# A change to a kernel

A Trainium2 kernel in Tile. Each change is traced through the code before it is run; then its result is given, and at the end why.

## The reference

~~~python
import numpy as np
def setup_inputs():
    batch, seq, dim = 16, 512, 1024
    num_loras = 8
    return {
        "x": np.random.randn(batch, seq, dim).astype(np.float32),
        "router_weights": np.random.randn(dim, num_loras).astype(np.float32),
    }
def reference(x: np.ndarray, router_weights: np.ndarray) -> np.ndarray:
    logits = np.matmul(x, router_weights)
    exp_logits = np.exp(logits - np.max(logits, axis=-1, keepdims=True))
    return (exp_logits / np.sum(exp_logits, axis=-1, keepdims=True)).astype(np.float32)
import numpy as _np_drawn
_drawn = setup_inputs
def setup_inputs():
    _np_drawn.random.seed(160462276)
    return _drawn()
~~~

## The kernel

This version passes the check below.

~~~python
from contextlib import ExitStack
import concourse.bass as bass
import concourse.tile as tile
from concourse import bass_utils, mybir
from concourse.masks import make_identity
from concourse._compat import with_exitstack
@with_exitstack
def kernel_body(
    ctx: ExitStack,
    tc: tile.TileContext,
    x: bass.AP,
    router_weights: bass.AP,
    out: bass.AP,
):
    nc = tc.nc
    P = 128
    B, S, D = x.shape
    D2, N = router_weights.shape
    assert D2 == D
    M = B * S
    KO = D // P
    J = M // P
    x_rows = x.rearrange("b s d -> (b s) d").rearrange("(p j) d -> p j d", p=P)
    out_rows = out.rearrange("b s n -> (b s) n").rearrange("(p j) n -> p j n", p=P)
    fp32 = mybir.dt.float32
    bf16 = mybir.dt.bfloat16
    Exp = mybir.ActivationFunctionType.Exp
    X = mybir.AxisListType.X
    ALU = mybir.AluOpType
    LOADS = [1, 1, 2] + [4] * 14 + [2, 1, 1]
    GROUPS = [8] * 7 + [4, 2, 1, 1]
    assert sum(LOADS) == J and sum(GROUPS) == J
    STORES = {6: (0, 56), len(GROUPS) - 1: (56, J)}
    const = ctx.enter_context(tc.tile_pool(name="const", bufs=1))
    xpool = ctx.enter_context(tc.tile_pool(name="x", bufs=1))
    xtp = ctx.enter_context(tc.tile_pool(name="xT", bufs=4))
    sm = ctx.enter_context(tc.tile_pool(name="sm", bufs=2))
    psum_t = ctx.enter_context(tc.tile_pool(name="psum_t", bufs=4, space=bass.MemoryType.PSUM))
    psum_l = ctx.enter_context(tc.tile_pool(name="psum_l", bufs=3, space=bass.MemoryType.PSUM))
    x_of = []
    with tc.manual_schedule():
        identity = const.tile([P, P], bf16)
        w_f32 = const.tile([P, KO, N], fp32)
        w_bf = const.tile([P, KO, N], bf16)
        outv = const.tile([P, J, N], fp32)
        nc.sync.dma_start(
            out=w_f32[:],
            in_=router_weights.rearrange("(ko ki) n -> ki ko n", ki=P),
        )
        j0 = 0
        for i, r in enumerate(LOADS):
            xb = xpool.tile([P, r, D], bf16, name=f"x_{i}", tag=f"x_{i}")
            nc.gpsimd.dma_start(out=xb[:], in_=x_rows[:, j0:j0 + r, :])
            x_of += [(xb, k) for k in range(r)]
            j0 += r
            if i == 0:
                make_identity(nc, identity)
        nc.vector.tensor_copy(out=w_bf[:], in_=w_f32[:])
        group_of = [(g, k) for g, n in enumerate(GROUPS) for k in range(n)]
        first = [sum(GROUPS[:g]) for g in range(len(GROUPS))]
        logits = {}
        pend = None
        def project(j, xT):
            g, k = group_of[j]
            if k == 0:
                logits[g] = psum_l.tile([P, GROUPS[g], N], fp32, name="lg")
            for ko in range(KO):
                nc.tensor.matmul(
                    logits[g][:, k, :],
                    lhsT=xT[:, ko, :],
                    rhs=w_bf[:, ko, :],
                    start=(ko == 0),
                    stop=(ko == KO - 1),
                )
            if k == GROUPS[g] - 1:
                softmax(g)
        def softmax(g):
            n, a = GROUPS[g], first[g]
            lg = logits.pop(g)
            mx = sm.tile([P, n, 1], fp32, name="mx")
            nc.vector.reduce_max(mx[:, :, 0], lg[:], axis=X)
            ex = sm.tile([P, n, N], fp32, name="ex")
            nc.vector.tensor_tensor(
                out=ex[:], in0=lg[:], in1=mx[:].broadcast_to([P, n, N]), op=ALU.subtract
            )
            ev = sm.tile([P, n, N], fp32, name="ev")
            nc.scalar.activation(ev[:], ex[:], func=Exp)
            ssum = sm.tile([P, n, 1], fp32, name="ssum")
            nc.vector.reduce_sum(ssum[:, :, 0], ev[:], axis=X)
            inv = sm.tile([P, n, 1], fp32, name="inv")
            nc.vector.reciprocal(inv[:], ssum[:])
            nc.vector.tensor_tensor(
                out=outv[:, a:a + n, :], in0=ev[:], in1=inv[:].broadcast_to([P, n, N]), op=ALU.mult
            )
            if g in STORES:
                lo, hi = STORES[g]
                nc.sync.dma_start(out=out_rows[:, lo:hi, :], in_=outv[:, lo:hi, :])
        for j in range(J):
            xb, k = x_of[j]
            pt = psum_t.tile([P, KO, P], bf16, name="pt")
            for ko in range(KO):
                nc.tensor.transpose(pt[:, ko, :], xb[:, k, ko * P:(ko + 1) * P], identity[:])
            xT = xtp.tile([P, KO, P], bf16, name="xT")
            nc.vector.tensor_copy(out=xT[:], in_=pt[:])
            if pend is not None:
                project(*pend)
            pend = (j, xT)
        project(*pend)
_INS = ['x', 'router_weights']
_OUTS = [((16, 512, 8), 'float32')]
def kernel(**inputs):
    import numpy as _np
    import concourse.bacc as _bacc
    import concourse.tile as _tile
    from concourse import mybir as _mybir
    from concourse.bass_utils import run_bass_kernel_spmd as _run
    nc = _bacc.Bacc("TRN2", target_bir_lowering=False, num_devices=1)
    arrays, args = {}, []
    for name in _INS:
        a = _np.ascontiguousarray(inputs[name])
        if a.dtype.kind in "iu":
            a = a.astype(_np.int64)
        arrays[f"in_{name}_dram"] = a
        args.append(nc.dram_tensor(f"in_{name}_dram", a.shape, _mybir.dt.from_np(a.dtype), kind="ExternalInput").ap())
    for i, (shape, dtype) in enumerate(_OUTS):
        dt = _mybir.dt.from_np(_np.dtype(dtype))
        args.append(nc.dram_tensor(f"out_{i}_dram", shape, dt, kind="ExternalOutput").ap())
    with _tile.TileContext(nc) as tc:
        kernel_body(tc, *args)
    r = _run(nc, [arrays], core_ids=[0])
    got = tuple(r.results[0][f"out_{i}_dram"] for i in range(len(_OUTS)))
    return got[0]
~~~

## The check

Each version is built for the chip and then run in the instruction-level simulator with its race detector on. The run must end, and the outputs must be finite and agree with the reference within bounds. A version can fail by a data race, a semaphore race, a deadlock, NaN or inf, wrong values, a read of memory that it has not written, or a refusal by the build. The simulator fills memory that was never written with NaN and refuses most reads of bytes that still belong to an earlier tile. Tile gives a tile its slot at its first write; tiles of one tag take their slots in the order in which the code first writes them, while other ready work may be reordered; a deadlock over slots is found when the kernel is built.

## Change 1, to the kernel above

~~~diff
--- before.py
+++ after.py
@@ -1,8 +1,8 @@
+import copy
 from contextlib import ExitStack
 import concourse.bass as bass
 import concourse.tile as tile
 from concourse import bass_utils, mybir
-from concourse.masks import make_identity
 from concourse._compat import with_exitstack
 @with_exitstack
 def kernel_body(
@@ -27,85 +27,333 @@
     Exp = mybir.ActivationFunctionType.Exp
     X = mybir.AxisListType.X
     ALU = mybir.AluOpType
-    LOADS = [1, 1, 2] + [4] * 14 + [2, 1, 1]
-    GROUPS = [8] * 7 + [4, 2, 1, 1]
-    assert sum(LOADS) == J and sum(GROUPS) == J
-    STORES = {6: (0, 56), len(GROUPS) - 1: (56, J)}
-    const = ctx.enter_context(tc.tile_pool(name="const", bufs=1))
-    xpool = ctx.enter_context(tc.tile_pool(name="x", bufs=1))
-    xtp = ctx.enter_context(tc.tile_pool(name="xT", bufs=4))
-    sm = ctx.enter_context(tc.tile_pool(name="sm", bufs=2))
-    psum_t = ctx.enter_context(tc.tile_pool(name="psum_t", bufs=4, space=bass.MemoryType.PSUM))
-    psum_l = ctx.enter_context(tc.tile_pool(name="psum_l", bufs=3, space=bass.MemoryType.PSUM))
-    x_of = []
-    with tc.manual_schedule():
-        identity = const.tile([P, P], bf16)
-        w_f32 = const.tile([P, KO, N], fp32)
-        w_bf = const.tile([P, KO, N], bf16)
-        outv = const.tile([P, J, N], fp32)
-        nc.sync.dma_start(
-            out=w_f32[:],
-            in_=router_weights.rearrange("(ko ki) n -> ki ko n", ki=P),
-        )
-        j0 = 0
+    LOADS = [4] * 13 + [2, 2, 2] + [1] * 5
+    PIECES = [4, 2, 2]
+    G = 8
+    TRIPS = 29
+    LOOP_T = 2 * TRIPS
+    ALONE = 3
+    DONE = 56
+    assert sum(LOADS) == J - 1 and sum(PIECES) == KO
+    VN, SN = 5, 3
+    place = [16640]
+    def sb(name, shape, dtype):
+        size = mybir.dt.size(dtype)
+        for n in shape[1:]:
+            size *= n
+        at = place[0]
+        place[0] = -(-(at + size) // 64) * 64
+        return nc.alloc_sbuf_tensor_at(name, shape, dtype, offset=at).ap()
+    def ps(name, shape, dtype):
+        return nc.alloc_psum_tensor(name, shape, dtype).ap()
+    with tc.tile_critical():
+        X_AT = place[0]
+        xa = sb("x_all", [P, J, D], bf16)
+        x_f32 = sb("x_f32", [P, LOADS[0], D], fp32)
+        identity = sb("identity", [P, P], bf16)
+        ident = sb("ident", [P, P], fp32)
+        w8 = sb("w8", [KO, P, N], fp32)
+        w_bf = sb("w_bf", [P, KO, N], bf16)
+        outv = sb("outv", [P, J, N], fp32)
+        filler = sb("filler", [P, 512], bf16)
+        xTv = [sb(f"xTv{i}", [P, VN, P], bf16) for i in range(2)]
+        xTs = [sb(f"xTs{i}", [P, SN, P], bf16) for i in range(2)]
+        xTz = [sb(f"xTz{i}", [P, n, P], bf16) for i, n in enumerate(PIECES)]
+        mx = [sb(f"mx{i}", [P, G, 1], fp32) for i in range(2)]
+        ex = [sb(f"ex{i}", [P, G, N], fp32) for i in range(2)]
+        ev = [sb(f"ev{i}", [P, G, N], fp32) for i in range(2)]
+        ssum = [sb(f"ssum{i}", [P, G, 1], fp32) for i in range(2)]
+        inv = [sb(f"inv{i}", [P, G, 1], fp32) for i in range(2)]
+        low = sb("low", [P, ALONE], fp32)
+        ev3 = sb("ev3", [P, ALONE, N], fp32)
+        sum3 = sb("sum3", [P, ALONE, 1], fp32)
+        inv3 = sb("inv3", [P, ALONE, 1], fp32)
+        LG_AT = 0x2000000
+        lg = ps("lg", [P, 2, G, 64], fp32)
+        ptv = [ps(f"ptv{i}", [P, 8, P], bf16) for i in range(2)]
+        pts = [ps(f"pts{i}", [P, 8, P], bf16) for i in range(2)]
+        spare = ps("spare", [P, 512], fp32)
+        extra = ps("extra", [P, 8, 64], fp32)
+        sem = tc.alloc_semaphore
+        s_f = [sem(f"s_f{i}") for i in range(2)]
+        s_w = sem("s_w")
+        s_ld = [sem(f"s_ld{i}") for i in range(len(LOADS))]
+        s_z = [sem(f"s_z{i}") for i in range(len(PIECES))]
+        s_cast = sem("s_cast")
+        s_id = sem("s_id")
+        s_idb = sem("s_idb")
+        s_fill = sem("s_fill")
+        s_wt = sem("s_wt")
+        s_wb = sem("s_wb")
+        s_xr = sem("s_xr")
+        s_tv = sem("s_tv")
+        s_ts = sem("s_ts")
+        s_cv = [sem(f"s_cv{i}") for i in range(2)]
+        s_cs = [sem(f"s_cs{i}") for i in range(2)]
+        s_zt = [sem(f"s_zt{i}") for i in range(len(PIECES))]
+        s_zc = [sem(f"s_zc{i}") for i in range(len(PIECES))]
+        s_p = sem("s_p")
+        s_ex = sem("s_ex")
+        s_ev = sem("s_ev")
+        s_low = sem("s_low")
+        s_e3 = sem("s_e3")
+        s_out = sem("s_out")
+        s_st = [sem(f"s_st{i}") for i in range(2)]
+        first = [sum(LOADS[:i]) for i in range(len(LOADS))]
+        load_of = [i for i, r in enumerate(LOADS) for _ in range(r)]
+        cols = [sum(PIECES[:i]) for i in range(len(PIECES))]
+        sp = nc.sync
+        for i in range(2):
+            sp.dma_start(
+                out=x_f32[:, 2 * i:2 * i + 2, :], in_=x_rows[:, 2 * i:2 * i + 2, :]
+            ).then_inc(s_f[i], 16)
+        for k in range(LOADS[0]):
+            sp.wait_ge(s_cast, k + 1).then_inc(s_xr, 1)
+        for i in range(1, len(LOADS)):
+            n = min(LOADS[i], LOOP_T + 1 - first[i])
+            if n > 0:
+                sp.wait_ge(s_ld[i], 16).then_inc(s_xr, n)
+        sp.wait_ge(s_z[0], 16)
+        sp.wait_ge(s_out, DONE // G)
+        sp.dma_start(out=out_rows[:, 0:DONE, :], in_=outv[:, 0:DONE, :]).then_inc(s_st[0], 16)
+        sp.wait_ge(s_out, DONE // G + 2)
+        sp.dma_start(out=out_rows[:, DONE:J, :], in_=outv[:, DONE:J, :]).then_inc(s_st[1], 16)
+        for s in s_st:
+            sp.wait_ge(s, 16)
         for i, r in enumerate(LOADS):
-            xb = xpool.tile([P, r, D], bf16, name=f"x_{i}", tag=f"x_{i}")
-            nc.gpsimd.dma_start(out=xb[:], in_=x_rows[:, j0:j0 + r, :])
-            x_of += [(xb, k) for k in range(r)]
-            j0 += r
-            if i == 0:
-                make_identity(nc, identity)
-        nc.vector.tensor_copy(out=w_bf[:], in_=w_f32[:])
-        group_of = [(g, k) for g, n in enumerate(GROUPS) for k in range(n)]
-        first = [sum(GROUPS[:g]) for g in range(len(GROUPS))]
-        logits = {}
-        pend = None
-        def project(j, xT):
-            g, k = group_of[j]
-            if k == 0:
-                logits[g] = psum_l.tile([P, GROUPS[g], N], fp32, name="lg")
-            for ko in range(KO):
-                nc.tensor.matmul(
-                    logits[g][:, k, :],
-                    lhsT=xT[:, ko, :],
-                    rhs=w_bf[:, ko, :],
-                    start=(ko == 0),
-                    stop=(ko == KO - 1),
+            if i:
+                nc.gpsimd.dma_start(
+                    out=xa[:, first[i]:first[i] + r, :], in_=x_rows[:, first[i]:first[i] + r, :]
+                ).then_inc(s_ld[i], 16)
+            if i == 2:
+                nc.gpsimd.memset(ident, 0.0)
+                nc.gpsimd.affine_select(
+                    out=ident, in_=ident, compare_op=ALU.not_equal, fill=1.0, base=0,
+                    pattern=[[-1, P]], channel_multiplier=1,
+                ).then_inc(s_id, 1)
+                nc.gpsimd.memset(filler, 0.5).then_inc(s_fill, 1)
+        for i, n in enumerate(PIECES):
+            c = slice(cols[i] * P, (cols[i] + n) * P)
+            nc.gpsimd.dma_start(out=xa[:, J - 1, c], in_=x_rows[:, J - 1, c]).then_inc(s_z[i], 16)
+        pe = nc.tensor
+        r_x = [pe.alloc_register(f"rx{c}") for c in range(KO)]
+        r_l = pe.alloc_register("rl")
+        for c, r in enumerate(r_x):
+            pe.reg_mov(r, X_AT + D * 2 + c * P * 2 + (P - 1) * 2)
+        pe.reg_mov(r_l, LG_AT)
+        def at(ap, like, r):
+            return mybir.RegisterAccessPattern(
+                ap=ap, dtype=like.dtype, memsetref=like.tensor.name + "_set",
+                regref=r.name, is_regloc_offset=False, reg_ap_offset=r.name,
+                const_ap_offset=0, const_sub_tensor_id=0,
+            )
+        def again(like, **k):
+            return pe.add_instruction(copy.replace(like, name=f"I-{nc.next_id()}", **k))
+        def turn_ap(b, c):
+            return (ptv if c < VN else pts)[b][:, c if c < VN else c - VN, :]
+        def chunk(b, c):
+            return xTv[b][:, c, :] if c < VN else xTs[b][:, c - VN, :]
+        def loop_turn(b):
+            for c in range(KO):
+                if c == 0:
+                    pe.wait_ge(s_xr, 1)
+                t = again(
+                    turn_like,
+                    ins=(turn_like.ins[0], at([[J * D, P], [1, P]], xa, r_x[c])),
+                    outs=(pe.lower_ap(turn_ap(b, c), opt=False),),
                 )
-            if k == GROUPS[g] - 1:
-                softmax(g)
-        def softmax(g):
-            n, a = GROUPS[g], first[g]
-            lg = logits.pop(g)
-            mx = sm.tile([P, n, 1], fp32, name="mx")
-            nc.vector.reduce_max(mx[:, :, 0], lg[:], axis=X)
-            ex = sm.tile([P, n, N], fp32, name="ex")
-            nc.vector.tensor_tensor(
-                out=ex[:], in0=lg[:], in1=mx[:].broadcast_to([P, n, N]), op=ALU.subtract
+                if c == 0:
+                    t.then_inc(s_xr, -1)
+                if c == VN - 1:
+                    t.then_inc(s_tv, 1)
+                if c == KO - 1:
+                    t.then_inc(s_ts, 1)
+            for c in range(KO):
+                pe.reg_add(r_x[c], r_x[c], D * 2)
+        def turn(j):
+            for c in range(KO):
+                t = pe.transpose(turn_ap(j % 2, c), xa[:, j, c * P:(c + 1) * P], identity)
+                if c == VN - 1:
+                    t.then_inc(s_tv, 1)
+                if c == KO - 1:
+                    t.then_inc(s_ts, 1)
+            return t
+        def multiply(b, dst):
+            for c in range(KO):
+                if c == 0:
+                    pe.wait_ge(s_cv[b], 1)
+                if c == VN:
+                    pe.wait_ge(s_cs[b], 1)
+                if dst is None:
+                    m = again(
+                        mult_like,
+                        ins=(
+                            pe.lower_ap(w_bf[:, c, :], opt=False),
+                            pe.lower_ap(chunk(b, c), opt=False, for_matmul_weights=True),
+                        ),
+                        outs=(at([[2 * G * 64, P], [1, N]], lg, r_l),),
+                        start_tensor_calc=(c == 0),
+                        stop_tensor_calc=(c == KO - 1),
+                    )
+                else:
+                    m = pe.matmul(
+                        dst, lhsT=chunk(b, c), rhs=w_bf[:, c, :],
+                        start=(c == 0), stop=(c == KO - 1),
+                    )
+                if c == 0:
+                    m.then_inc(s_cv[b], -1)
+                if c == VN:
+                    m.then_inc(s_cs[b], -1)
+                if c == KO - 1:
+                    m.then_inc(s_p, 1)
+            if dst is None:
+                pe.reg_add(r_l, r_l, 256)
+                pe.reg_alu(r_l, r_l, -4097, ALU.bitwise_and)
+        def fill():
+            return pe.matmul(spare, lhsT=filler[:, 0:P], rhs=filler, start=True, stop=True)
+        w_ps = extra[:, 0:N, 0:KO]
+        pe.wait_ge(s_id, 1)
+        pe.wait_ge(s_w, 16)
+        for n in range(N):
+            t = pe.transpose(w_ps[:, n, :], w8[:, :, n], ident[0:KO, 0:KO])
+        t.then_inc(s_wt, 1)
+        pe.wait_ge(s_fill, 1)
+        mult_like = fill().ins
+        pe.wait_ge(s_idb, 1)
+        pe.wait_ge(s_xr, 1).then_inc(s_xr, -1)
+        turn_like = pe.transpose(turn_ap(0, 0), xa[:, 0, 0:P], identity).ins
+        turn(0)
+        pe.wait_ge(s_wb, 1)
+        with pe.Fori(0, TRIPS):
+            loop_turn(1)
+            multiply(0, None)
+            fill()
+            loop_turn(0)
+            multiply(1, None)
+            fill()
+        def dst_of(j):
+            if j < J - ALONE:
+                return lg[:, (j // G) % 2, j % G, 0:N]
+            return (lg[:, 0, 0, 0:N], extra[:, 0, 0:N], lg[:, 1, G - 1, 0:N])[j - J + ALONE]
+        for j in range(LOOP_T, J - 2):
+            pe.wait_ge(s_ld[load_of[j + 1]], 16)
+            turn(j + 1)
+            multiply(j % 2, dst_of(j))
+        z_bank = [pts[1][:, 0:PIECES[0], :], ptv[1][:, 0:PIECES[1], :], ptv[0][:, 0:PIECES[2], :]]
+        Z_ORDER = (0, 1, 2)
+        def turn_piece(i):
+            pe.wait_ge(s_z[i], 16)
+            for c in range(PIECES[i]):
+                k = (cols[i] + c) * P
+                t = pe.transpose(z_bank[i][:, c, :], xa[:, J - 1, k:k + P], identity)
+            t.then_inc(s_zt[i], 1)
+        turn_piece(0)
+        turn_piece(1)
+        multiply((J - 2) % 2, dst_of(J - 2))
+        turn_piece(2)
+        todo = [(i, c) for i in Z_ORDER for c in range(PIECES[i])]
+        for k, (i, c) in enumerate(todo):
+            if c == 0:
+                pe.wait_ge(s_zc[i], 1)
+            m = pe.matmul(
+                dst_of(J - 1), lhsT=xTz[i][:, c, :], rhs=w_bf[:, cols[i] + c, :],
+                start=(k == 0), stop=(k == KO - 1),
             )
-            ev = sm.tile([P, n, N], fp32, name="ev")
-            nc.scalar.activation(ev[:], ex[:], func=Exp)
-            ssum = sm.tile([P, n, 1], fp32, name="ssum")
-            nc.vector.reduce_sum(ssum[:, :, 0], ev[:], axis=X)
-            inv = sm.tile([P, n, 1], fp32, name="inv")
-            nc.vector.reciprocal(inv[:], ssum[:])
-            nc.vector.tensor_tensor(
-                out=outv[:, a:a + n, :], in0=ev[:], in1=inv[:].broadcast_to([P, n, N]), op=ALU.mult
-            )
-            if g in STORES:
-                lo, hi = STORES[g]
-                nc.sync.dma_start(out=out_rows[:, lo:hi, :], in_=outv[:, lo:hi, :])
-        for j in range(J):
-            xb, k = x_of[j]
-            pt = psum_t.tile([P, KO, P], bf16, name="pt")
-            for ko in range(KO):
-                nc.tensor.transpose(pt[:, ko, :], xb[:, k, ko * P:(ko + 1) * P], identity[:])
-            xT = xtp.tile([P, KO, P], bf16, name="xT")
-            nc.vector.tensor_copy(out=xT[:], in_=pt[:])
-            if pend is not None:
-                project(*pend)
-            pend = (j, xT)
-        project(*pend)
+        m.then_inc(s_p, 1)
+        act = nc.scalar
+        act.dma_start(
+            out=w8, in_=router_weights.rearrange("(ko ki) n -> ko ki n", ko=KO)
+        ).then_inc(s_w, 16)
+        for k in range(LOADS[0]):
+            if k % 2 == 0:
+                act.wait_ge(s_f[k // 2], 16)
+            act.copy(xa[:, k, :], x_f32[:, k, :]).then_inc(s_cast, 1)
+        def power(g, n):
+            act.wait_ge(s_ex, g + 1)
+            act.activation(ev[g % 2][:, 0:n, :], ex[g % 2][:, 0:n, :], func=Exp).then_inc(s_ev, 1)
+        def power_alone(k):
+            act.wait_ge(s_low, k + 1)
+            act.activation(
+                ev3[:, k, :], dst_of(J - ALONE + k), func=Exp, bias=low[:, k:k + 1]
+            ).then_inc(s_e3, 1)
+        def act_copy(j):
+            act.wait_ge(s_ts, j + 1)
+            act.copy(xTs[j % 2], pts[j % 2][:, 0:SN, :]).then_inc(s_cs[j % 2], 1)
+        for j in range(J - 2):
+            act_copy(j)
+            if j >= G and j % G == 1:
+                power(j // G - 1, G)
+        power(DONE // G, J - ALONE - DONE)
+        power_alone(0)
+        act_copy(J - 2)
+        act.wait_ge(s_zt[0], 1)
+        act.copy(xTz[0], z_bank[0]).then_inc(s_zc[0], 1)
+        power_alone(1)
+        power_alone(2)
+        dve = nc.vector
+        dve.wait_ge(s_id, 1)
+        dve.tensor_copy(out=identity, in_=ident).then_inc(s_idb, 1)
+        dve.wait_ge(s_wt, 1)
+        dve.tensor_copy(out=w_bf, in_=w_ps.rearrange("p n ko -> p ko n")).then_inc(s_wb, 1)
+        def dve_copy(j):
+            dve.wait_ge(s_tv, j + 1)
+            dve.tensor_copy(out=xTv[j % 2], in_=ptv[j % 2][:, 0:VN, :]).then_inc(s_cv[j % 2], 1)
+        def group(g, n):
+            b = g % 2
+            rows = lg[:, b, 0:n, 0:N]
+            def peak():
+                dve.wait_ge(s_p, g * G + n)
+                dve.reduce_max(mx[b][:, 0:n, 0], rows, axis=X)
+            def diff():
+                dve.tensor_tensor(
+                    out=ex[b][:, 0:n, :], in0=rows, in1=mx[b][:, 0:n, :].broadcast_to([P, n, N]),
+                    op=ALU.subtract,
+                ).then_inc(s_ex, 1)
+            def total():
+                dve.wait_ge(s_ev, g + 1)
+                dve.reduce_sum(ssum[b][:, 0:n, 0], ev[b][:, 0:n, :], axis=X)
+            def recip():
+                dve.reciprocal(inv[b][:, 0:n, :], ssum[b][:, 0:n, :])
+            def scale():
+                dve.tensor_tensor(
+                    out=outv[:, g * G:g * G + n, :], in0=ev[b][:, 0:n, :],
+                    in1=inv[b][:, 0:n, :].broadcast_to([P, n, N]), op=ALU.mult,
+                ).then_inc(s_out, 1)
+            return [peak, diff, total, recip, scale]
+        def low_alone(k):
+            dve.wait_ge(s_p, J - ALONE + k + 1)
+            dve.reduce_max(
+                low[:, k:k + 1], dst_of(J - ALONE + k), axis=X, negate=True
+            ).then_inc(s_low, 1)
+        def dve_piece(i):
+            dve.wait_ge(s_zt[i], 1)
+            dve.tensor_copy(out=xTz[i], in_=z_bank[i]).then_inc(s_zc[i], 1)
+        later = []
+        for j in range(J - 2):
+            dve_copy(j)
+            if j >= G and j % G == 0:
+                later += group(j // G - 1, G)
+            if later:
+                later.pop(0)()
+        assert not later
+        later = group(DONE // G, J - ALONE - DONE)
+        later.pop(0)()
+        later.pop(0)()
+        low_alone(0)
+        dve_copy(J - 2)
+        later.pop(0)()
+        dve_piece(1)
+        dve_piece(2)
+        low_alone(1)
+        low_alone(2)
+        for f in later:
+            f()
+        dve.wait_ge(s_e3, ALONE)
+        dve.reduce_sum(sum3[:, :, 0], ev3, axis=X)
+        dve.reciprocal(inv3, sum3)
+        dve.tensor_tensor(
+            out=outv[:, J - ALONE:J, :], in0=ev3, in1=inv3.broadcast_to([P, ALONE, N]), op=ALU.mult
+        ).then_inc(s_out, 1)
 _INS = ['x', 'router_weights']
 _OUTS = [((16, 512, 8), 'float32')]
 def kernel(**inputs):
~~~

### Trace

1. The hunks, in order.
- Imports: `copy` is added and `make_identity` is removed.
- Constants: `LOADS` has 21 entries summing to 63; `PIECES` is 4, 2, 2; `TRIPS` is 29; `DONE` is 56.
- The pools are replaced by one `tc.tile_critical()` with hand-placed SBUF tensors from byte 16640, PSUM tensors `lg`, `ptv`, `pts`, `spare`, `extra`, and hand semaphores.
- SP: two fp32 loads, the relay into `s_xr`, two stores.
- GpSimd: casting loads into `xa`, `ident`, `filler`, three pieces of row 63.
- PE: registers `r_x`, `r_l`, weight transposes, a `Fori` loop, a tail for rows 58 to 63.
- ScalarE: `w8` load, casts of rows 0 to 3, copies into `xTs`, exponentials.
- VectorE: `identity`, `w_bf`, copies into `xTv`, softmax steps.
- Removed: every wait that Tile generated, those between instructions of one engine included.

2. Space. PSUM: `lg` is 2·8·64·4 = 4096 bytes, 2 banks; `ptv` 2, `pts` 2, `spare` 1, `extra` 1. That makes 8 of 8 banks. SBUF: `xa` 131072, `x_f32` 16384, the rest about 16 KiB, ending near 177 KiB of 224 KiB. Both fit.

3. Operands. The casting loads are on GpSimd; the SP and ScalarE loads are fp32 to fp32. No GpSimd or DMA operand lies in PSUM. `diff` has one PSUM input, `rows`. The weight transpose takes `w8[:, :, n]` of shape [8, 128] and writes `w_ps[:, n, :]` of shape [128, 8], fp32 to fp32. Nothing here is illegal.

4. Does `s_xr` balance? SP adds 4 for the casts, 48 for loads 1 to 12, 6 for loads 13 to 15, and `min(1, 59 - 58)` = 1 for load 16; load 17 gives 0. The total is 59. PE takes 1 before `turn(0)` and 2·29 = 58 in the loop. The count is cumulative in row order, so the wait for row j passes only after j+1 increments. However, SP's increments are not ordered with PE's `wait_ge(s_xr, 1)` or its `then_inc(s_xr, -1)`: the value seen at row 1 can be 1, 2 or 3. The data stay protected, while a semaphore report remains possible.

5. The loop by hand. Trip 0 turns rows 1 and 2 and multiplies rows 0 and 1. Trip 14 turns 29 and 30, multiplies 28 and 29. Trip 28 turns 57 and 58, multiplies 56 and 57. `r_l` steps by 256 bytes: row 8 is at offset 2048 (bank 1), row 16 reaches 4096 and the mask -4097 returns it to 0. Row 57 is at 57·256 mod 4096 = 2304, bank 1 slot 1, which agrees with `dst_of`. The tail turns 59 to 62 behind `s_ld[17..20]`.

6. The start of `r_x` is `X_AT + D * 2 + c * P * 2 + (P - 1) * 2`, the last element of the chunk, with pattern `[1, P]`. Read forward, chunk 7 of row 1 would run 127 elements into row 2. The lowering of a register-addressed stationary operand is not printed and the Trainium skill does not say, so no finding rests on this.

7. Reuse of the transpose buffers. `turn` of row j+1 overwrites `ptv[(j+1)%2]` and `pts[(j+1)%2]` after `multiply` of row j-1, which waited on `s_cv` and `s_cs` for those copies. `dve_copy(j)` overwrites `xTv[j%2]` after `s_tv >= j+1`, raised by a transpose issued after the matmuls of row j-2; the Trainium skill, "PSUM — Partial Sum Buffer", states that matmuls start and complete in program order. Each `s_cv[b]` moves between 0 and 1 along this chain. These buffers are covered.

8. Bank conflicts on `lg`. `peak` of group 0 waits `s_p >= 8`, when PE moves to bank 1. Row 16 returns to bank 0 behind `dve_copy(16)`, seven copies after `diff` of group 0. Row 61 goes to bank 0 while group 7 is read in bank 1. Row 63 writes bank 1 behind `s_zc[0]`, which ScalarE raises after `power(7, 5)` has passed `s_ex >= 8`. `power_alone(k)` follows `low_alone(k)` through `s_low`. No two engines meet in one bank.

9. Deadlock in the tail? `low_alone(0)` needs `s_p >= 62`, from copies of row 61 that both engines issue earlier. `multiply` of row 62 needs `act_copy(62)`, behind `power_alone(0)`, which needs only `s_low >= 1`. `dve_piece(2)` follows that multiply. `s_out` reaches 7 + 1 + 1 = 9, the value of `DONE // G + 2`. Every wait is met.

10. Neighbours on GpSimd. `nc.gpsimd.memset(ident, 0.0)` is followed at once by `affine_select(out=ident, in_=ident, ...)`, with no increment on the memset and no wait. The Trainium skill, "GPSIMD Engine Reference", says completion gates only what waits on the semaphore and does not hold back the next Pool instruction. Its measured failure concerns partitions written by another core; here each core reads its own 16. The pair has no semaphore edge, but the stated hazard does not settle it. It is the earliest unordered pair.

11. Neighbours on VectorE. `peak` writes `mx[b]` with no `then_inc`, and `diff` reads `mx[b]` with no wait. For groups 0 to 6 one `dve_copy` lies between them, and likewise between `total`, `recip` and `scale`. The Trainium skill, "VectorE: DVE Perf Modes", reports that a same-engine read after write without a semaphore reads stale data, and that one intervening operation removed this in measurement. That softens groups 0 to 6 on the chip, though no semaphore orders them.

12. Four pairs in the tail have no intervening operation. `later.pop(0)()` twice runs `peak` then `diff` of group 7 back to back on `mx[1]`. `for f in later: f()` runs `recip` then `scale` back to back on `inv[1]`. The last three lines write `sum3`, read it in `dve.reciprocal(inv3, sum3)`, and read `inv3` in the final `tensor_tensor`, with a wait only on `s_e3` ahead of them. By the rule cited in step 11 these four pairs are unordered reads after writes in SBUF, on every schedule. The passing version had these dependencies tracked tile by tile; the critical section leaves synchronization to the printed lines, which hold none.

13. Weighing. Space, operands, counts, banks and the wait graph close. Open are the `ident` pair (earliest), the unordered traffic on `s_xr` (possible, data safe), the start of `r_x` (undecided), and the VectorE pairs on `mx`, `ssum`, `inv`, `sum3` and `inv3` (certain in the tail except on `ssum`, possible from group 0). The certain fault ranks first. The forecast is a failure by a data race between instructions of one engine, reported at `ident` or `mx[0]` at the earliest and at `mx[1]` of group 7 at the latest, with a semaphore report on `s_xr` as the next most likely outcome.

Verdict before the run: it fails with a data race (chance of passing: 14 in 100).

### Result

The version failed with a data race.

~~~text
RaceCondition: Single-core race (core 0)
READ(ident_60) without proper synchronization with prior op WRITE(ident_60) which is Pool instruction #7, but this READ is only synchronized with Pool instructions through #4.
Prior Instruction I-117 :  PL Memset out=[dt.float32@ident_60_set:[[128, 128], [1, 128]]] mode=Const constant=0 
Current Instruction I-118 :  PL TensorScalarAffineSelect out=[dt.float32@ident_60_set:[[128, 128], [1, 128]]] in=[R[Pool_val_1065353216_119], dt.float32@ident_60_set:[[128, 128], [1, 128]]] base=0 pattern=[[-1, 128]] channel_multiplier=1 compare_op=AluOpType.not_equal fill_value=nan  update:S[s_id]++1
~~~

## Trying a fix

Step 10 found it: the prior WRITE, Pool #7, is I-117, the memset of `ident`; the READ is I-118, `affine_select`, synchronized only through #4. A repair must make the second wait for the first. Steps 11 and 12 name the same slip on VectorE, mended too.

~~~diff
--- before.py
+++ after.py
@@ -100,4 +100,6 @@
         s_out = sem("s_out")
         s_st = [sem(f"s_st{i}") for i in range(2)]
+        s_zero = sem("s_zero")
+        s_v = sem("s_v")
         first = [sum(LOADS[:i]) for i in range(len(LOADS))]
         load_of = [i for i, r in enumerate(LOADS) for _ in range(r)]
@@ -127,5 +129,6 @@
                 ).then_inc(s_ld[i], 16)
             if i == 2:
-                nc.gpsimd.memset(ident, 0.0)
+                nc.gpsimd.memset(ident, 0.0).then_inc(s_zero, 1)
+                nc.gpsimd.wait_ge(s_zero, 1)
                 nc.gpsimd.affine_select(
                     out=ident, in_=ident, compare_op=ALU.not_equal, fill=1.0, base=0,
@@ -304,6 +307,7 @@
             def peak():
                 dve.wait_ge(s_p, g * G + n)
-                dve.reduce_max(mx[b][:, 0:n, 0], rows, axis=X)
+                dve.reduce_max(mx[b][:, 0:n, 0], rows, axis=X).then_inc(s_v, 1)
             def diff():
+                dve.wait_ge(s_v, 3 * g + 1)
                 dve.tensor_tensor(
                     out=ex[b][:, 0:n, :], in0=rows, in1=mx[b][:, 0:n, :].broadcast_to([P, n, N]),
@@ -312,8 +316,10 @@
             def total():
                 dve.wait_ge(s_ev, g + 1)
-                dve.reduce_sum(ssum[b][:, 0:n, 0], ev[b][:, 0:n, :], axis=X)
+                dve.reduce_sum(ssum[b][:, 0:n, 0], ev[b][:, 0:n, :], axis=X).then_inc(s_v, 1)
             def recip():
-                dve.reciprocal(inv[b][:, 0:n, :], ssum[b][:, 0:n, :])
+                dve.wait_ge(s_v, 3 * g + 2)
+                dve.reciprocal(inv[b][:, 0:n, :], ssum[b][:, 0:n, :]).then_inc(s_v, 1)
             def scale():
+                dve.wait_ge(s_v, 3 * g + 3)
                 dve.tensor_tensor(
                     out=outv[:, g * G:g * G + n, :], in0=ev[b][:, 0:n, :],
@@ -350,6 +356,8 @@
             f()
         dve.wait_ge(s_e3, ALONE)
-        dve.reduce_sum(sum3[:, :, 0], ev3, axis=X)
-        dve.reciprocal(inv3, sum3)
+        dve.reduce_sum(sum3[:, :, 0], ev3, axis=X).then_inc(s_v, 1)
+        dve.wait_ge(s_v, 3 * (DONE // G) + 4)
+        dve.reciprocal(inv3, sum3).then_inc(s_v, 1)
+        dve.wait_ge(s_v, 3 * (DONE // G) + 5)
         dve.tensor_tensor(
             out=outv[:, J - ALONE:J, :], in0=ev3, in1=inv3.broadcast_to([P, ALONE, N]), op=ALU.mult
~~~

The select now starts after the memset's completion. On VectorE, `s_v` counts three increments per group, 24 over eight groups, then 25 and 26 for `sum3` and `inv3`; each wait follows its own increment in program order, so none can deadlock. A hidden second fault remains possible in the PE loop, at the decrements of `s_xr` and `s_cv` or the register addresses of step 6. Passing is somewhat likelier than not. Chance of passing: 62 in 100.

The patched version failed with a semaphore race.

~~~text
SemaphoreRace: PE (I-212) waits for semaphore $133 s_xr >= 1 but is not ordered after PE (I-183) (decremented it to 0), which can make it false again: on hardware the wait may pass before that, after it, or never.
~~~

### A second try, on top of the first

The first fault is gone; another that it hid shows. PE's I-212 waits for `s_xr >= 1`, unordered after I-183, PE's decrement to 0: likely `pe.wait_ge(s_xr, 1).then_inc(s_xr, -1)`, ahead of the loop's wait. A stale 1 can pass before the lowering lands. In the loop, row j+2's wait follows `multiply` of row j, which proves only the turn of row j finished, not row j+1's decrement. `s_cv` and `s_cs` slip alike: nothing awaited between proves the lowering two rows earlier. A repair must supply waits that nothing lowers: `s_cast` or `s_ld` per row, and `j // 2 + 1` on the copy counters. Parity counters would mend `s_xr` alone, so the trips are written out, keeping order, buffers and fills.

~~~diff
--- before.py
+++ after.py
@@ -86,5 +86,4 @@
         s_wt = sem("s_wt")
         s_wb = sem("s_wb")
-        s_xr = sem("s_xr")
         s_tv = sem("s_tv")
         s_ts = sem("s_ts")
@@ -110,10 +109,4 @@
                 out=x_f32[:, 2 * i:2 * i + 2, :], in_=x_rows[:, 2 * i:2 * i + 2, :]
             ).then_inc(s_f[i], 16)
-        for k in range(LOADS[0]):
-            sp.wait_ge(s_cast, k + 1).then_inc(s_xr, 1)
-        for i in range(1, len(LOADS)):
-            n = min(LOADS[i], LOOP_T + 1 - first[i])
-            if n > 0:
-                sp.wait_ge(s_ld[i], 16).then_inc(s_xr, n)
         sp.wait_ge(s_z[0], 16)
         sp.wait_ge(s_out, DONE // G)
@@ -140,39 +133,13 @@
             nc.gpsimd.dma_start(out=xa[:, J - 1, c], in_=x_rows[:, J - 1, c]).then_inc(s_z[i], 16)
         pe = nc.tensor
-        r_x = [pe.alloc_register(f"rx{c}") for c in range(KO)]
-        r_l = pe.alloc_register("rl")
-        for c, r in enumerate(r_x):
-            pe.reg_mov(r, X_AT + D * 2 + c * P * 2 + (P - 1) * 2)
-        pe.reg_mov(r_l, LG_AT)
-        def at(ap, like, r):
-            return mybir.RegisterAccessPattern(
-                ap=ap, dtype=like.dtype, memsetref=like.tensor.name + "_set",
-                regref=r.name, is_regloc_offset=False, reg_ap_offset=r.name,
-                const_ap_offset=0, const_sub_tensor_id=0,
-            )
-        def again(like, **k):
-            return pe.add_instruction(copy.replace(like, name=f"I-{nc.next_id()}", **k))
         def turn_ap(b, c):
             return (ptv if c < VN else pts)[b][:, c if c < VN else c - VN, :]
         def chunk(b, c):
             return xTv[b][:, c, :] if c < VN else xTs[b][:, c - VN, :]
-        def loop_turn(b):
-            for c in range(KO):
-                if c == 0:
-                    pe.wait_ge(s_xr, 1)
-                t = again(
-                    turn_like,
-                    ins=(turn_like.ins[0], at([[J * D, P], [1, P]], xa, r_x[c])),
-                    outs=(pe.lower_ap(turn_ap(b, c), opt=False),),
-                )
-                if c == 0:
-                    t.then_inc(s_xr, -1)
-                if c == VN - 1:
-                    t.then_inc(s_tv, 1)
-                if c == KO - 1:
-                    t.then_inc(s_ts, 1)
-            for c in range(KO):
-                pe.reg_add(r_x[c], r_x[c], D * 2)
         def turn(j):
+            if j < LOADS[0]:
+                pe.wait_ge(s_cast, j + 1)
+            else:
+                pe.wait_ge(s_ld[load_of[j]], 16)
             for c in range(KO):
                 t = pe.transpose(turn_ap(j % 2, c), xa[:, j, c * P:(c + 1) * P], identity)
@@ -182,35 +149,17 @@
                     t.then_inc(s_ts, 1)
             return t
-        def multiply(b, dst):
+        def multiply(j, dst):
+            b = j % 2
             for c in range(KO):
                 if c == 0:
-                    pe.wait_ge(s_cv[b], 1)
+                    pe.wait_ge(s_cv[b], j // 2 + 1)
                 if c == VN:
-                    pe.wait_ge(s_cs[b], 1)
-                if dst is None:
-                    m = again(
-                        mult_like,
-                        ins=(
-                            pe.lower_ap(w_bf[:, c, :], opt=False),
-                            pe.lower_ap(chunk(b, c), opt=False, for_matmul_weights=True),
-                        ),
-                        outs=(at([[2 * G * 64, P], [1, N]], lg, r_l),),
-                        start_tensor_calc=(c == 0),
-                        stop_tensor_calc=(c == KO - 1),
-                    )
-                else:
-                    m = pe.matmul(
-                        dst, lhsT=chunk(b, c), rhs=w_bf[:, c, :],
-                        start=(c == 0), stop=(c == KO - 1),
-                    )
-                if c == 0:
-                    m.then_inc(s_cv[b], -1)
-                if c == VN:
-                    m.then_inc(s_cs[b], -1)
+                    pe.wait_ge(s_cs[b], j // 2 + 1)
+                m = pe.matmul(
+                    dst, lhsT=chunk(b, c), rhs=w_bf[:, c, :],
+                    start=(c == 0), stop=(c == KO - 1),
+                )
                 if c == KO - 1:
                     m.then_inc(s_p, 1)
-            if dst is None:
-                pe.reg_add(r_l, r_l, 256)
-                pe.reg_alu(r_l, r_l, -4097, ALU.bitwise_and)
         def fill():
             return pe.matmul(spare, lhsT=filler[:, 0:P], rhs=filler, start=True, stop=True)
@@ -222,25 +171,17 @@
         t.then_inc(s_wt, 1)
         pe.wait_ge(s_fill, 1)
-        mult_like = fill().ins
+        fill()
         pe.wait_ge(s_idb, 1)
-        pe.wait_ge(s_xr, 1).then_inc(s_xr, -1)
-        turn_like = pe.transpose(turn_ap(0, 0), xa[:, 0, 0:P], identity).ins
         turn(0)
         pe.wait_ge(s_wb, 1)
-        with pe.Fori(0, TRIPS):
-            loop_turn(1)
-            multiply(0, None)
-            fill()
-            loop_turn(0)
-            multiply(1, None)
-            fill()
         def dst_of(j):
             if j < J - ALONE:
                 return lg[:, (j // G) % 2, j % G, 0:N]
             return (lg[:, 0, 0, 0:N], extra[:, 0, 0:N], lg[:, 1, G - 1, 0:N])[j - J + ALONE]
-        for j in range(LOOP_T, J - 2):
-            pe.wait_ge(s_ld[load_of[j + 1]], 16)
+        for j in range(J - 2):
             turn(j + 1)
-            multiply(j % 2, dst_of(j))
+            multiply(j, dst_of(j))
+            if j < LOOP_T:
+                fill()
         z_bank = [pts[1][:, 0:PIECES[0], :], ptv[1][:, 0:PIECES[1], :], ptv[0][:, 0:PIECES[2], :]]
         Z_ORDER = (0, 1, 2)
@@ -253,5 +194,5 @@
         turn_piece(0)
         turn_piece(1)
-        multiply((J - 2) % 2, dst_of(J - 2))
+        multiply(J - 2, dst_of(J - 2))
         turn_piece(2)
         todo = [(i, c) for i in Z_ORDER for c in range(PIECES[i])]
~~~

No semaphore is lowered any more. Row j waits for its own cast or load, and copy j brings its parity counter to `j // 2 + 1`, up to 32 for row 62, so each wait is met once and stays met. The register addresses of step 6 disappear with the loop, and `dst_of` gives the same slots. A hidden race in the tail or on the logits banks remains possible, but steps 7 to 9 hold, so passing is likely. Chance of passing: 80 in 100.

The patched version passed the check.

The check passes, so both reported faults are cured in it; no version was run on a chip. The loop is given up for written-out trips. No run reported the VectorE pairs or `s_cv` and `s_cs`, so those hunks are not proven. The message gives no line for I-183 or I-212. If each call makes one numbered instruction, the 29 numbers from one to the other fit the first transpose of `loop_turn(1)`, which carries `t.then_inc(s_xr, -1)`, and the wait that opens `loop_turn(0)`; the guess that I-183 is the wait ahead of the loop is then false. "A repair must supply waits that nothing lowers" is too strict: ordering each wait after the earlier decrement would also do. "steps 7 to 9 hold" is false: step 7's counters no longer move "between 0 and 1"; they rise to 32 for even rows and 31 for odd rows.

## Why change 1 failed

The deciding rule comes from the first message: queue order on Pool does not count as ordering for a read after a write. Inside `tc.tile_critical()` the only synchronization is what the printed lines give. The passing kernel called `make_identity(nc, identity)` outside any critical section; its body is not printed, and Tile's generated semaphores likely covered it.

The second message gives a rule for lowered counters: a wait must be ordered after every earlier decrement that can make it false again, and program order on PE does not supply that for a decrement carried by a transpose or a matmul. The printed lines of the kernel before change 1 hold no such counter.

The check is stricter than the Trainium skill, "GPSIMD Engine Reference", which measures stale reads only where a different core wrote the partitions. Both Pool instructions cover the same 128 partitions, so each core reads its own 16. Harm on a chip is not settled (not run).

The trace in hindsight. Step 10 found the reported pair but left it undecided; step 13 rested its certainty on the VectorE tail pairs of step 12, which no run reported. Step 13 also named `s_xr` as the next most likely report, and the second run bore that out.

Step 4 blamed the wrong partner. SP's increments come in order after those that a wait counted and are safe; PE's own decrement is the hazard. "The data stay protected" is therefore false: a wait that passes before the decrement lands counts an old increment again. For the same reason step 4's "passes only after j+1 increments" and step 13's "data safe" are false. Its "1, 2 or 3" is false too, since nothing holds SP back until PE reaches row 1. Step 7's "These buffers are covered" rests on the same kind of wait, on `s_cv` and `s_cs`.

The patched version has no register address, so step 6 stays undecided. In step 2 the end is byte 180032, just under 176 KiB and not 177.

To carry over. When a kernel moves from Tile pools into `tc.tile_critical()`, check at least every pair on one engine where the later instruction reads what the earlier wrote, set-up code on GpSimd included, for a wait that covers the writer, or an explicit drain, before the reader. The earliest such pair in time is the one to expect in the report. Where a counter is lowered, check also that the next wait on it is ordered after that decrement.
